# A change to a kernel

A Trainium2 kernel in raw Bass. Each change is traced through the code before it is run; then its result is given, and at the end why.

## The inputs

From the reference program:

~~~python
D_MODEL = 1024
BATCH = 1
SEQ = 256
DEPTH = 2
GRID_W = 64
CTX_LEN = 256
N_MIXERS = 2
N_RET_LAYERS = (DEPTH + 1) // 2
N_DIFF_LAYERS = DEPTH // 2
RET_HEADS = 4
RET_DK = D_MODEL // RET_HEADS
RET_DV = 2 * RET_DK
RET_CHUNK = 128
RET_IN = 2 * RET_HEADS * RET_DK + 3 * RET_HEADS * RET_DV
DIFF_HEADS = 8
DIFF_D = D_MODEL // (2 * DIFF_HEADS)
DIFF_Q_BLOCK = 128
FFN_HIDDEN = ((8 * D_MODEL // 3 + 127) // 128) * 128
CONV_W = 3
ROPE_BASE = 10000.0
EPS = 1e-6
DEPTH_2 = 1
HEAD_DIM = 64
N_HEADS_A = 8
N_HEADS_B = 8
D_A = N_HEADS_A * HEAD_DIM
D_B = N_HEADS_B * HEAD_DIM
N_IDX_HEADS = 8
IDX_DIM = 64
D_RNN = 512
N_RNN_BLOCKS = 8
RNN_BLOCK = D_RNN // N_RNN_BLOCKS
CONV_WIDTH = 4
LRU_C = 8.0
D_FF = 4 * D_MODEL
MOBA_BLOCK = 256
MOBA_TOPK = 3
DSA_MAX_TOPK = 256
Q_BLOCK = 128
N_BUCKETS = 32
MAX_DISTANCE = 128
N_BRANCHES = 3
N_ATTN_HEADS = N_HEADS_A + N_HEADS_B
NEG = -1e30
D_IN = sum(IN_SPLITS)
IN_OFFSETS = tuple(int(o) for o in np.cumsum(IN_SPLITS)[:-1])
def setup_inputs(seed=0):
    out = dict(first_inputs(seed))
    for name, value in second_inputs(seed + 1).items():
        if name != "x":
            out[name + "_2"] = value
    return out
def setup_inputs(seed=0):
    import zlib
    import numpy as np
    out = dict(_drawn_inputs(seed))
    spreads = {}
    factors = {'diff_lq1': 2.963,
     'diff_lk1': 4.29,
     'diff_lq2': 2.922,
     'diff_lk2': 3.953,
     'ffn_conv_b': 5.168,
     'b_r_2': 8.0,
     'b_i_2': 4.522}
    for name, (base, spread) in spreads.items():
        noise = np.random.default_rng([zlib.crc32(name.encode()), seed]).standard_normal(out[name].shape)
        drawn = base * np.exp(spread * noise) if base else spread * noise
        out[name] = __import__('jax').numpy.asarray(drawn.astype(out[name].dtype))
    for name, factor in factors.items():
        out[name] = (out[name] * factor).astype(out[name].dtype)
    return out
~~~

## The kernel

This version passes the check below. Parts that the changes do not touch are left out, as marked.

~~~python
import math
from contextlib import ExitStack
import numpy as np
import concourse.bass as bass
from concourse import mybir
ALU = mybir.AluOpType
ACT = mybir.ActivationFunctionType
AX = mybir.AxisListType
F32 = mybir.dt.float32
F32R = mybir.dt.float32r
BF16 = mybir.dt.bfloat16
P = 128
D = 1024
# ... lines 14 to 18 left out
RH, RDK, RDV = 4, 256, 512
FH = 2816
FT = FH // P
# ... lines 22 to 29 left out
SLOTS = 4
# ... lines 31 to 40 left out
    half = width // 2
# ... lines 42 to 110 left out
    def mark(self, ins, sem):
        ins.then_inc(sem, 1)
        self.n[sem.name] = self.n.get(sem.name, 0) + 1
        self.last = sem
    def settle(self):
        if self.last is not None:
            self.eng.wait_ge(self.last, self.value(self.last))
# ... lines 118 to 125 left out
class Count:
    def __init__(self):
        self.base, self.i, self.per, self.start = 0, None, 0, 0
    def now(self):
        return self.base if self.i is None else self.base + self.i * self.per
    def next(self):
        v = self.now()
        self.base += 1
        return v
# ... lines 135 to 142 left out
def build(nc, a, out):
    ctx = ExitStack()
    with ctx:
        def sb(name, shape, dt=F32):
            return ctx.enter_context(nc.sbuf_tensor(name, shape, dt))
        def sem(name):
            return ctx.enter_context(nc.semaphore(name))
# ... lines 150 to 160 left out
        res = sb("res", [P, 4, D])
# ... lines 162 to 172 left out
        st = sb("st", [P, 72])
# ... lines 174 to 176 left out
        epsc = sb("epsc", [P, 1])
# ... lines 178 to 180 left out
        ps = ctx.enter_context(nc.psum_tensor("ps", [P, 8, 512], F32))
# ... lines 182 to 205 left out
        xn = area(8, 4, D)
        ptmp = area(0, 4, 512)
        gb = area(44, 2, D)
        gn = area(52, D)
        ytmp = area(60, 2, D)
# ... lines 211 to 213 left out
        gated_rows = [area(40, D), area(56, D)]
# ... lines 215 to 262 left out
        main, side = 0, 4
# ... lines 264 to 278 left out
        def tiles_of(nt, part):
            return range(part * nt // 2, (part + 1) * nt // 2)
# ... lines 281 to 283 left out
        ak_hi, ak_lo = sem("ak_hi"), sem("ak_lo")
        unit_used = sem("unit_used")
        turned = sem("turned")
        act_evac = sem("act_evac")
        emptied = sem("emptied")
        act_own = sem("act_own")
        vec_own = sem("vec_own")
# ... lines 291 to 302 left out
        y_rms, y_gated, h_done = sem("y_rms"), sem("y_gated"), sem("h_done")
# ... lines 304 to 309 left out
        x_loaded, ctx_loaded, decay_loaded = sem("x_loaded"), sem("ctx_loaded"), sem("decay_loaded")
        rows_done = sem("rows_done")
# ... lines 312 to 318 stand in the diff
        u_low = sem("u_low")
        gate_loaded = sem("gate_loaded")
# ... lines 321 to 356 left out
        S_RETO = 4 * RH
        S_UP0 = S_RETO + 8
        S_DIF = S_UP0 + 11 + 6
# ... lines 360 to 462 left out
        def _(pe):
            S, G, A = Count(), Count(), Count()
            def open_group():
                half = 4 * (G.base % 2)
                g = G.next()
                if not (isinstance(g, int) and g < 2):
                    pe.wait_ge(emptied, g - 1)
# ... lines 470 to 481 left out
            def step_tokens(tiles, n=512, skip=lambda t: 0, fresh=False):
                hb = open_group()
                for j in units(fresh):
# ... lines 485 to 491 left out
                    mm.then_inc(unit_used, 1)
            def step_features(n, fresh=False):
                hb = open_group()
                for j in units(fresh):
# ... lines 496 to 501 left out
                    mm.then_inc(unit_used, 1)
# ... lines 503 to 515 left out
            def step_down(bank0, tiles, first, last, late=True, kt=None, half=False, src=None, finish=False):
# ... lines 517 to 520 left out
                for p, some in enumerate(passes):
                    for j in range(SLOTS):
# ... lines 523 to 535 left out
                        if p == len(passes) - 1:
                            mm.then_inc(unit_used, 1)
                        elif j == SLOTS - 1:
                            mm.then_inc(rows_done, 1)
# ... lines 540 to 543 left out
            def begin_row():
                if G.next():
                    pe.wait_ge(emptied, G.now() - 1)
            turned_norms = [0]
            def turn_normed(nt):
                halves = [open_group()]
                turned_norms[0] += 1
                def turn(hb, half, part):
                    for b in range(4):
                        for t in tiles_of(nt, part):
                            f = half * 4 + b
                            o = ps[:, hb + b, t * P:(t + 1) * P] if nt == 4 else \
                                ps[:, hb + b // 2, (b % 2) * 256 + t * P:(b % 2) * 256 + (t + 1) * P]
                            mm = pe.transpose(o, xn[:, t, f * P:(f + 1) * P], ident[:, :])
# ... lines 558 to 566 stand in the diff
                                keep_clock(ps[:, halves[0] + 3, 384:TOK], 16)
                            halves.append(open_group())
                        mm = turn(halves[half], half, part)
                        if part:
# ... lines 571 to 577 stand in the diff
            def all_emptied():
                pe.wait_ge(emptied, G.now())
# ... lines 580 to 617 left out
            def dense_tokens(half, passes=((0, 1, 2, 3),), fresh=0):
                G.next()
                base = S.next() * SLOTS
                for x, tiles in enumerate(passes):
                    for j in range(SLOTS):
# ... lines 623 to 630 left out
                        if x == len(passes) - 1:
                            mm.then_inc(unit_used, 1)
# ... lines 633 to 692 left out
            for h in range(RH):
# ... lines 694 to 702 left out
                else:
                    mods_emptied(2 * h - 2)
                    pe.wait_ge(gated, 4 * h - 2)
                    for j in dense_tokens(main):
                        if j == 0:
                            pe.wait_ge(emptied, dense)
# ... lines 709 to 719 left out
                for j in dense_tokens(side):
                    if j == 0:
                        pe.wait_ge(emptied, dense + 1)
# ... lines 723 to 736 left out
                for j in dense_tokens(main):
                    if j == 0:
                        pe.wait_ge(emptied, dense + 2)
# ... lines 740 to 744 left out
                for j in dense_tokens(side):
                    if j == 0:
                        pe.wait_ge(emptied, dense + 3)
# ... lines 748 to 753 left out
            def project_rows(half, part):
                for s in range(RH):
                    x = A.next()
                    base = S.next() * SLOTS
                    for j in range(SLOTS):
# ... lines 759 to 766 left out
                        mm.then_inc(unit_used, 1)
                        yield s, j
            mods_emptied(6)
            pe.wait_ge(gated, 4 * RH - 2)
            last = G.now()
            G.next()
            for s, j in project_rows(main, 0):
                if (s, j) == (0, 0):
                    pe.wait_ge(emptied, last)
                    attend(pb, BWD_READS, (0, 1), side)
                elif (s, j) == (0, 2):
                    pe.wait_ge(gated, 4 * RH - 1)
                    attend(pb, BWD_READS, (2, 3), side)
                elif (s, j) == (1, 1):
                    pe.wait_ge(gated, 4 * RH)
# ... lines 782 to 787 left out
            for s, j in project_rows(side, 1):
                if (s, j) == (2, 0):
                    pe.wait_ge(y_gated, 2)
                    turn_part(4, norm_b[1][0:2], main)
            def dense_features(half, passes=((0, TOK),), fresh=0):
                g = G.next()
                if g != first_up:
                    pe.wait_ge(emptied, g - 1)
                base = S.next() * SLOTS
                for x, (c, n) in enumerate(passes):
                    for j in range(SLOTS):
# ... lines 799 to 807 left out
                        if x == len(passes) - 1:
                            mm.then_inc(unit_used, 1)
# ... lines 810 to 812 left out
            for i in range(11):
                half, other = (main, side) if i % 2 == 0 else (side, main)
                if i == 0:
                    for j in dense_features(half, ((0, SEQ), (SEQ, SEQ)), fresh=3):
                        if j == 2:
                            pe.wait_ge(y_gated, 4)
# ... lines 819 to 826 left out
                for j in dense_features(half):
                    if i in (3, 5, 7, 8) and j == 1:
                        pe.wait_ge(emptied, first_up + i)
# ... lines 830 to 835 left out
            def project(nt, steps, late=True, src=None, half=False, kt=0):
                halves = [open_group() for _ in range(nt // 2)]
# ... lines 838 to 852 left out
            def project_parts(x_half, c_half):
                bank0 = lambda t: (x_half, c_half)[t // 2] + 2 * (t % 2)
                x, base = A.next(), S.next() * SLOTS
                for tiles in ((0, 1), (2, 3)):
                    open_group()
                    for j in range(SLOTS):
# ... lines 859 to 864 left out
                        if tiles[0]:
                            mm.then_inc(unit_used, 1)
# ... lines 867 to 874 left out
                for tiles in ((0, 1), (2, 3)):
                    for j in range(SLOTS):
# ... lines 877 to 882 left out
                        if tiles[0]:
                            mm.then_inc(unit_used, 1)
                        elif j == SLOTS - 1:
                            mm.then_inc(rows_done, 1)
                        yield tiles[0] // 2, j
            for part, j in project_parts(side, main):
                if (part, j) == (1, 2):
                    pe.wait_ge(y_gated, 6)
# ... lines 891 to 893 left out
            def turn_qk(i):
                pe.wait_ge(qk_rot, RH + i + 1)
# ... lines 896 to 903 left out
            def score(i, h, t):
                if (h, t) == (0, 0):
                    pe.wait_ge(dqkt_ready, i + 1)
                    pe.wait_ge(emptied, values_group[0])
# ... lines 908 to 923 left out
            def values(i):
                pe.wait_ge(dpt_ready, 2 * i + 2)
                pe.wait_ge(emptied, values_group[0])
# ... lines 927 to 939 left out
            def project_qk(i):
# ... lines 941 to 945 left out
                else:
                    pe.wait_ge(emptied, g - 2)
# ... lines 948 to 950 left out
                for x, tiles in enumerate(passes):
                    for j in range(SLOTS):
# ... lines 953 to 962 left out
                        if x == len(passes) - 1:
                            mm.then_inc(unit_used, 1)
                        yield SLOTS * x + j
            def project_v(i):
# ... lines 967 to 969 left out
                else:
                    pe.wait_ge(emptied, g - 1)
                for j in units():
# ... lines 973 to 979 left out
                    mm.then_inc(unit_used, 1)
# ... lines 981 to 994 left out
            def project_heads():
# ... lines 996 to 998 left out
                for s in range(2):
                    base = S.next() * SLOTS
                    for half in (range(0, 2), range(2, 4)):
# ... lines 1002 to 1004 left out
                        for z in ((0,), (1,)) if apart else ((0, 1),):
                            for j in half:
# ... lines 1007 to 1013 left out
                                if 1 in z:
                                    mm.then_inc(unit_used, 1)
                                elif j == 3:
                                    mm.then_inc(rows_done, 1)
                                if not apart:
                                    yield k
            for i in range(DH // 2):
                for j in project_qk(i):
                    if i:
                        attend_early(i - 1, j)
                    elif j == 2:
                        pe.wait_ge(y_gated, 8)
# ... lines 1026 to 1055 left out
            def mix_step(kind, n=512, fresh=False):
                g = G.next()
                half = 4 * (g % 2)
                pe.wait_ge(emptied, g - 1)
                for j in units(fresh):
# ... lines 1061 to 1071 left out
                    mm.then_inc(unit_used, 1)
                    yield j, 4 - half
            def other_emptied():
                pe.wait_ge(emptied, G.now() - 1)
# ... lines 1076 to 1211 left out
            def rows_by_tile(half, lh8, ll8, kt, first, last, done):
                base = S.next() * SLOTS
                for t in range(2):
                    for j in range(SLOTS):
# ... lines 1216 to 1220 left out
                        if t:
                            mm.then_inc(unit_used, 1)
# ... lines 1223 to 1263 left out
        def _(act):
# ... lines 1265 to 1269 left out
            def split(size=UNIT, late=None, n=0, units=range(SLOTS)):
                s = W.next() if units[-1] == SLOTS - 1 else W.now()
                if late:
                    A.next()
                for j in units:
                    act.wait_ge(raw_loaded[j], s * 32 + 160)
                    if not (isinstance(s, int) and s == 0):
                        act.wait_ge(unit_used, s * SLOTS + (j - SLOTS + 1))
                    T.mark(act.activation(wh[:, j, 0:size], raw[:, j, 0:size], ACT.Copy), hi_done)
                    if late:
                        T.mark(act.activation(ah[:, j, 0:n], late(j), ACT.Copy), ak_hi)
            def step_full():
# ... lines 1282 to 1284 left out
                act.wait_ge(unit_used, S.next() * SLOTS + SLOTS)
# ... lines 1286 to 1300 left out
            def row_square(src, t, square, root, done):
                T.settle()
                T.mark(act.activation(junk[:, :], src, ACT.Square, scale=float(D) ** -0.5,
                                      accum_out=st[:, square + t:square + t + 1]), act_own)
                T.settle()
                T.mark(act.activation(st[:, root + t:root + t + 1], st[:, square + t:square + t + 1], ACT.Sqrt, bias=epsc[:, 0:1]), done)
            def apply_even(p, j, hb, x, k):
# ... lines 1308 to 1312 left out
                T.mark(act.activation(x[:, f, :], normed_out(hb, f), ACT.Identity, scale=acol[:, k, f:f + 1], bias=shift(k, f)), act_own)
                T.settle()
                act.wait_ge(part_odd, SLOTS * p + j + 1)
                T.mark(act.activation(uh[:, f:f + 2, k * SEQ:(k + 1) * SEQ], x[:, f:f + 2, :], ACT.Copy), part_hi)
            def split_rows(part, s, units):
                W.next() if units[-1] == SLOTS - 1 else None
                step = S_RETO + RH * part + s
                for j in units:
                    act.wait_ge(raw_loaded[j], step * 32 + 160)
                    act.wait_ge(unit_used, step * SLOTS + (j - SLOTS + 1))
# ... lines 1323 to 1328 stand in the diff
                        waits(t)
                    if T.last is not None:
                        T.settle()
                    T.mark(act.activation(junk[:, 0:width], src(t), ACT.Square, scale=float(width) ** -0.5,
                                          accum_out=st[:, cols[0] + t:cols[0] + t + 1]), act_own)
                T.settle()
                n = len(tiles)
                return act.activation(st[:, cols[1] + tiles[0]:cols[1] + tiles[0] + n],
                                      st[:, cols[0] + tiles[0]:cols[0] + tiles[0] + n], ACT.Sqrt, bias=epsc[:, 0:1])
# ... lines 1338 to 1348 stand in the diff
                act.wait_ge(acol_ready, norms[0])
                for half in range(2):
                    hb = group_full()
                    for b, c, f, k in blocks_of(nt, half, 0):
                        T.mark(act.activation(normed_block(nt, half, b, c), ps[:, hb + b, c * 256:(c + 1) * 256],
                                              ACT.Identity, scale=acol[:, k, f:f + 1], bias=shift(k, f)), act_own)
                    T.settle()
                    u, x = parts_of(uh, nt, half)
                    T.mark(act.activation(u[:, 0:2, :], x[:, 0:2, :], ACT.Copy), u_high)
                    halves[0] += 1
                    act.wait_ge(u_half, halves[0])
                    T.mark(act.activation(u[:, 2:4, :], x[:, 2:4, :], ACT.Copy), act_evac)
            def start_late(src, n, done):
                if done:
                    act.wait_ge(emptied, done)
                T.settle()
                A.next()
                for j in range(SLOTS):
                    T.mark(act.activation(ah[:, j, 0:n], src(j), ACT.Copy), ak_hi)
            shift0 = [0]
            halves = [0]
# ... lines 1370 to 1427 left out
            for h in range(RH):
# ... lines 1429 to 1442 left out
                for z in range(2):
                    T.mark(act.activation(dec[:, z, :], kdist[:, z, :], ACT.Exp,
                                          scale=lgt[:, 4, h + 4 * z:h + 4 * z + 1]), (act_own, decay_exp)[z])
# ... lines 1446 to 1482 left out
            act.wait_ge(yt_vec, 2 * RH)
# ... lines 1484 to 1488 left out
            def square_h(n):
                act.wait_ge(h_done, n + 1)
                row_square(res[:, n % 4, :], n % 4, 0, 4, row_rms)
            act.wait_ge(unit_used, (S_RETO + RH) * SLOTS)
# ... lines 1493 to 1511 left out
            def project(source, n, after):
                act.wait_ge(emptied, after)
# ... lines 1514 to 1524 left out
            def rows_full(part):
                if part == 0:
                    projections[0] += 1
                    act.wait_ge(rows_done, projections[0] + 1)
                else:
                    act.wait_ge(unit_used, S.now() * SLOTS)
            def finish_rows(nt):
                halves = [4 * ((par.base + z) % 2) for z in range(nt // 2)]
                par.base += nt // 2
                bank = lambda t: halves[t // 2] + 2 * (t % 2)
# ... lines 1535 to 1544 stand in the diff
            F = Count()
            def read_ffn(ft, n):
                p = par.base % 2
                hb = step_full()
                for m in range(2):
                    T.mark(act.activation(lin[:, p, m, 0:n], ps[:, hb + 2 + m, 0:n], ACT.Identity,
                                          scale=conv_col(n, ft + (FT + m)), bias=conv_col(n, ft + (3 * FT + m))),
                           (act_own, ffn_lin)[m])
                act.wait_ge(ffn_conv, F.next() + 1)
                T.mark(act.activation(lin[:, p, :, 0:n], lin[:, p, :, 0:n], ACT.Silu), act_evac)
            first = par.now()
            for i in range(11):
                if i == 0:
                    act.wait_ge(unit_used, S_UP0 * SLOTS)
# ... lines 1559 to 1577 left out
                    start_late(lambda j: hid[:, j, :], TOK, first + 2)
                    split(units=range(3, 4))
                read_ffn(2 * i, TOK)
# ... lines 1581 to 1586 stand in the diff
            split(units=range(0, 1))
            for n in (4, 5):
# ... lines 1589 to 1594 left out
            act.wait_ge(unit_used, S_DIF * SLOTS)
# ... lines 1596 to 1627 left out
            def rms_values(i):
                for h in range(2):
                    act.wait_ge(dvalued, 2 * i + h + 1)
                    for t in range(2):
                        o = 2 * h + t
                        T.settle()
                        T.mark(act.activation(junk[:, 0:P], ps[:, heads_v + h, t * P:(t + 1) * P], ACT.Square,
                                              scale=st[:, 56 + 2 * o:57 + 2 * o], accum_out=st[:, 16 + o:17 + o]), act_own)
                T.settle()
                T.mark(act.activation(st[:, 20:24], st[:, 16:20], ACT.Sqrt, scale=1.0 / P, bias=epsc[:, 0:1]), drms_done)
            def take_dy(i):
                act.wait_ge(dy_turned, i + 1)
                T.mark(act.activation(ah8[:, 2 * i:2 * i + 2, :], ps[:, heads_v, :].rearrange("p (h n) -> p h n", h=2), ACT.Copy,
                                      scale=lamt[:, 5:6]), dyt_hi)
# ... lines 1642 to 1654 left out
            for i in range(DH // 2):
# ... lines 1656 to 1663 left out
                        take_dprob(i - 1, h, heads_q + 2 * h)
                split(units=range(3, 4))
# ... lines 1666 to 1671 stand in the diff
            take_dy(last)
            S.base += 2
# ... lines 1674 to 1676 left out
            first = par.now()
            with act.Fori(0, 5) as i:
                for c, n in ((W, 2), (S, 2), (par, 2), (F, 2)):
                    c.enter(i, n)
                T.enter(i, {hi_done: 8, act_evac: 2, act_own: 2, ffn_lin: 2})
# ... lines 1682 to 1688 left out
            split(units=range(0, 3))
            start_late(lambda j: hid2[:, j, :], SEQ, first + 2)
# ... lines 1691 to 1696 stand in the diff
            def read_half(dst):
                hb = step_full()
                T.mark(act.activation(dst[:, 0:2, :], ps[:, hb:hb + 2, 0:SEQ], ACT.Copy), act_evac)
            def read_values(dst):
                hb = step_full()
                T.mark(act.activation(dst, ps[:, hb, :], ACT.Copy), act_evac)
            def read_gate(c):
# ... lines 1704 to 1706 left out
                T.mark(act.activation(gates3[c // 2][:, :, c % 2, :], ps[:, hb:hb + 2, :], ACT.Tanh, scale=0.5), act_evac)
# ... lines 1708 to 1754 left out
            for m in range(4):
                T.mark(act.activation(xcv[:, m, :], xcp[:, m, :], ACT.Identity,
                                      scale=gcol[:, CW0 + 12 + m:CW0 + 13 + m], bias=gcol[:, CB0 + m:CB0 + m + 1]),
# ... lines 1758 to 1826 left out
            T.mark(act.activation(lt, lt, ACT.Sqrt), lru_root)
# ... lines 1828 to 1832 left out
            T.mark(act.activation(uh[:, 0:4, SEQ:TOK], gy, ACT.Copy), yc_hi)
# ... lines 1834 to 1841 left out
            take_merged(1, 4 - half)
            par.base += 2
# ... lines 1844 to 1855 stand in the diff
                hb = step_full()
                T.mark(act.activation(hid3[:, ds(k, 4), :], ps[:, hb:hb + 4, 0:SEQ], ACT.Relu), act_evac)
            first = par.now()
# ... lines 1859 to 1870 left out
            act.wait_ge(emptied, par.now())
# ... lines 1872 to 1886 left out
        def _(vec):
# ... lines 1888 to 1890 left out
            def split(size=UNIT, late=None, n=0, units=range(SLOTS)):
                s = W.next() if units[-1] == SLOTS - 1 else W.now()
                x = A.next() if late else None
                for j in units:
                    vec.wait_ge(hi_done, s * SLOTS + (j + 1))
                    T.mark(vec.tensor_tensor(wl[:, j, 0:size], raw[:, j, 0:size], wh[:, j, 0:size], ALU.subtract), lo_done)
                    if late:
                        vec.wait_ge(ak_hi, x * SLOTS + (j + 1))
                        T.mark(vec.tensor_tensor(al[:, j, 0:n], late(j), ah[:, j, 0:n], ALU.subtract), ak_lo)
            def step_full():
# ... lines 1901 to 1903 left out
                vec.wait_ge(unit_used, S.next() * SLOTS + SLOTS)
# ... lines 1905 to 1911 left out
            def tick(sem):
                T.settle()
                T.mark(vec.memset(spare[:, :], 0.0), sem)
# ... lines 1915 to 1932 left out
            def sum_unit(u):
# ... lines 1934 to 1938 left out
                for c in range(2):
                    o, w = sums[q][:, c, :], aring[:, u % 2, :]
                    if k:
                        ins = vec.scalar_tensor_tensor(out=o, in0=w, scalar=c32[:, k, c:c + 1], in1=o, op0=ALU.mult, op1=ALU.add)
# ... lines 1943 to 1959 left out
            def own(ins):
                T.mark(ins, vec_own)
                T.settle()
# ... lines 1963 to 1986 left out
            def split_rows(part, s, units):
                a = A.next() if units[-1] == SLOTS - 1 else A.now()
                w = W.next() if units[-1] == SLOTS - 1 else W.now()
# ... lines 1990 to 1995 left out
            def norm_rows(nt, part, early=()):
                tiles = tiles_of(nt, part)
                rms_parts[0] += 1
                if early:
                    split(units=early)
                vec.wait_ge(rms_done, rms_parts[0])
# ... lines 2002 to 2009 stand in the diff
                    if scale0 is None:
                        ins = vec.tensor_copy(acol[:, k, :], gcol[:, gain0:gain0 + 8])
                    else:
                        ins = vec.scalar_tensor_tensor(out=acol[:, k, :], in0=mcols(k, scale0, 8), scalar=1.0,
# ... lines 2014 to 2019 stand in the diff
                        T.mark(vec.tensor_scalar(normed_block(nt, half, b, c), ps[:, hb + b, c * 256:(c + 1) * 256],
                                                 acol[:, k, f:f + 1],
                                                 mcols(k, scale0 - 8 + f, 1) if scale0 is not None else 0.0,
                                                 ALU.mult, ALU.add), u_half if (b, c, f, k) == mine[-1] else vec_own)
# ... lines 2024 to 2026 left out
                    vec.wait_ge(u_high, highs[0])
                    T.mark(vec.tensor_tensor(low[:, 0:2, :], x[:, 0:2, :], u[:, 0:2, :], ALU.subtract), u_low)
# ... lines 2029 to 2034 stand in the diff
                vec.wait_ge(decay_loaded, 32)
                own(vec.tensor_copy(lgt[:, 0, 8:12], gcol[:, LAM0:LAM0 + 4]))
# ... lines 2037 to 2040 left out
                own(vec.tensor_scalar(s, e, 2.0, None, ALU.add))
                own(vec.reciprocal(s, s))
                own(vec.tensor_tensor(s, e, s, ALU.mult))
                own(vec.tensor_tensor(e, s, s, ALU.mult))
                own(vec.tensor_scalar(q, e, 1.0 / 17, None, ALU.mult))
                for n in (15, 13, 11, 9, 7, 5, 3):
                    own(vec.scalar_tensor_tensor(out=q, in0=q, scalar=1.0 / n, in1=e, op0=ALU.add, op1=ALU.mult))
                own(vec.scalar_tensor_tensor(out=q, in0=q, scalar=1.0, in1=s, op0=ALU.add, op1=ALU.mult))
                own(vec.tensor_scalar(s, lgt[:, 0, :], 0.0, None, ALU.min))
                T.mark(vec.scalar_tensor_tensor(out=lgt[:, 4, :], in0=q, scalar=-2.0, in1=s, op0=ALU.mult, op1=ALU.add), lg_ready)
# ... lines 2051 to 2212 left out
            vec.wait_ge(yt_act, 2 * RH)
# ... lines 2214 to 2230 left out
            def take_gates(nt, dmas):
                if gates[0] == 0:
                    vec.wait_ge(x_loaded, 32)
                    vec.wait_ge(ctx_loaded, 32)
                gates[0] += 16 * dmas
# ... lines 2236 to 2261 stand in the diff
                seqs = n // SEQ
                vec.wait_ge(ffn_lin, F.next() + 1)
                views = [(lin[:, p, m, 0:n].rearrange("p (s n) -> p s n", s=seqs),
                          ps[:, hb + 2 + m, 0:n].rearrange("p (s n) -> p s n", s=seqs)) for m in range(2)]
                for tap in (0, 2):
                    for m, (x, g) in enumerate(views):
                        o, i_ = (x[:, :, 1:SEQ], g[:, :, 0:SEQ - 1]) if tap == 0 else (x[:, :, 0:SEQ - 1], g[:, :, 1:SEQ])
                        T.mark(vec.scalar_tensor_tensor(out=o, in0=i_, scalar=conv_col(n, ft + (tap * FT + m)),
                                                        in1=o, op0=ALU.mult, op1=ALU.add),
                               ffn_conv if (tap, m) == (2, 1) else vec_own)
                    if tap == 0:
                        T.settle()
# ... lines 2274 to 2295 stand in the diff
            normalise_row(5, 1, norm_b[1][1])
            split_rows(1, 1, range(2, 4))
# ... lines 2298 to 2301 left out
            split()
            S.base += 2 * RH
# ... lines 2304 to 2312 stand in the diff
                    split()
                elif i < 8:
# ... lines 2315 to 2335 left out
                    split(units=range(3, 4))
                read_ffn(2 * i, TOK)
# ... lines 2338 to 2353 stand in the diff
            apply_part(5, main, norm_b[0], 1, 0)
            par.base += 2
            vec.wait_ge(kdif_loaded, 16)
            vec.wait_ge(lam_loaded, 64)
            for z in range(2):
                own(vec.tensor_tensor(lamq[:, z, :], lamq[:, z, :], lamq[:, 2 + z, :], ALU.mult))
                T.mark(vec.tensor_reduce(lamt[:, z:z + 1], lamq[:, z, :], AX.X, ALU.add), (vec_own, lam_dots)[z])
            vec.wait_ge(lam_exp, 1)
            own(vec.tensor_tensor(lamt[:, 4:5], lamt[:, 3:4], lamt[:, 2:3], ALU.subtract))
            own(vec.tensor_scalar(lamt[:, 4:5], lamt[:, 4:5], -LAM_INIT, None, ALU.add))
            own(vec.tensor_scalar(lamt[:, 5:6], gcol[:, SUB0:SUB0 + 1], 1.0 - LAM_INIT, None, ALU.mult))
# ... lines 2365 to 2706 left out
            tick(emptied)
            par.base += 1
            def add_plain(part):
                hb = 4 * (par.base % 2)
                if part == 0:
                    plain[0] += 1
                    vec.wait_ge(rows_done, 3 + plain[0])
                else:
                    vec.wait_ge(unit_used, S.now() * SLOTS)
                    par.next()
                T.settle()
                r2 = res[:, part, :].rearrange("p (c n) -> p c n", c=2)
                T.mark(vec.tensor_tensor(r2, r2, ps[:, hb + 2 * part:hb + 2 * part + 2, :], ALU.add), h_ready)
# ... lines 2720 to 2722 left out
            for part in range(2):
                add_plain(part)
# ... lines 2725 to 2731 stand in the diff
                step_full()
                act_read()
                v = hid3[:, ds(k, 4), :]
                T.mark(vec.tensor_tensor(v, v, v, ALU.mult), emptied)
            with vec.Fori(0, 3) as i:
                for c, n in ((W, 2), (S, 2), (par, 2), (E, 2)):
                    c.enter(i, n)
                T.enter(i, {lo_done: 8, emptied: 2})
# ... lines 2740 to 2758 left out
            for t in range(2):
                add_plain(t)
                vec.wait_ge(rms_done, rms_parts[0] + 1 + t)
# ... lines 2762 to 2765 left out
        def _(pool):
# ... lines 2767 to 2773 left out
            def load_residual():
                pool.dma_start(res[:, 0:2, :], a["x"][0].rearrange("(t p) n -> p t n", p=P)).then_inc(x_loaded, 16)
                pool.dma_start(res[:, 2:4, :], a["ctx"][0].rearrange("(t p) n -> p t n", p=P)).then_inc(ctx_loaded, 16)
# ... lines 2777 to 2781 left out
            pool.memset(epsc[:, :], EPS).then_inc(eps_set, 1)
# ... lines 2783 to 2791 left out
            def load_gates(l, conds, part, gain):
                for c in range(conds):
                    pool.dma_start(gb[:, c, :], mods[l, c, part * D:(part + 1) * D].unsqueeze(0).to_broadcast([P, D])).then_inc(gate_loaded, 16)
# ... lines 2795 to 2812 left out
            for z, name in enumerate(("ret_decay_f", "ret_decay_b")):
                pool.dma_start(lgt[:, 0, 4 * z:4 * z + 4], a[name].to_broadcast([P, RH])).then_inc(decay_loaded, 16)
            pool.dma_start(kret, a["k_ret"]).then_inc(const_loaded, 16)
            pool.dma_start(kdif[:, :], a["k_dif"]).then_inc(kdif_loaded, 16)
            for u in range(8 * len(MODS)):
# ... lines 2818 to 2822 left out
                if u == 57:
                    pool.wait_ge(unit_used, (S_RETO + 2) * SLOTS)
# ... lines 2825 to 2827 left out
                if u == 61:
                    pool.wait_ge(unit_used, S_UP0 * SLOTS + 1)
# ... lines 2830 to 2835 left out
            pool.wait_ge(unit_used, S_DIF * SLOTS + 1)
            load_gates(1, 1, 2, 1)
            pool.wait_ge(unit_used, S_UP1 * SLOTS + 1)
            load_gates(1, 1, 5, 3)
            pool.wait_ge(unit_used, S_MIX * SLOTS + 1)
# ... lines 2841 to 2852 left out
            pool.wait_ge(unit_used, S_MUP * SLOTS + 1)
# ... lines 2854 to 2872 left out
~~~

## The check

Each version is built for the chip and then run in the instruction-level simulator with its race detector on. The run must end, and the outputs must be finite and agree with the reference within bounds. A version can fail by a data race, a semaphore race, a deadlock, NaN or inf, wrong values, a read of memory that it has not written, or a refusal by the build. The simulator fills memory that was never written with NaN and refuses most reads of bytes that still belong to an earlier tile.

## Change 1, to the kernel above

~~~diff
--- before.py
+++ after.py
@@ -312,7 +312,7 @@
         h_ready = sem("h_ready")
         rms_done = sem("rms_done")
         rstd_ready = sem("rstd_ready")
-        xn_act, xn_vec = sem("xn_act"), sem("xn_vec")
+        xn_vec = sem("xn_vec")
         acol_ready = sem("acol_ready")
         u_half = sem("u_half")
         u_high = sem("u_high")
@@ -558,9 +558,8 @@
                     return mm
                 for part in range(2):
                     for t in tiles_of(nt, part):
-                        v, x = (vec_turned, act_turned)[t % 2], (xn_vec, xn_act)[t % 2]
-                        v[0] += 1
-                        pe.wait_ge(x, v[0])
+                        vec_turned[0] += 1
+                        pe.wait_ge(xn_vec, vec_turned[0])
                     for half in range(2):
                         if half and not part:
                             if turned_norms[0] > 0:
@@ -571,7 +570,7 @@
                             mm.then_inc(turned, 1)
                     if not part and turned_norms[0] > 0:
                         keep_clock(ps[:, halves[0] + 3, 384:TOK], 10)
-            vec_turned, act_turned = [0], [0]
+            vec_turned = [0]
             def keep_clock(o, n):
                 for _ in range(n):
                     pe.matmul(o, ident[:, :], ident[:, :], start=True, stop=True)
@@ -1323,6 +1322,9 @@
                     T.mark(act.activation(wh[:, j, :], raw[:, j, :], ACT.Copy), hi_done)
                     o = part * SEQ
                     T.mark(act.activation(ah[:, j, o:o + SEQ], yt[:, 4 * s + j, o:o + SEQ], ACT.Copy), ak_hi)
+            def roots_next():
+                T.settle()
+                T.mark(act.activation(st[:, 71:72], epsc[:, 0:1], ACT.Sqrt), act_own)
             def rms(tiles, src, width, cols, waits=None):
                 for t in tiles:
                     if waits:
@@ -1338,11 +1340,9 @@
             def norm_rows(nt, part):
                 tiles = tiles_of(nt, part)
                 rms_parts[0] += 1
+                if rms_parts[0] > 1:
+                    act.wait_ge(rstd_ready, rms_parts[0] - 1)
                 T.mark(rms(tiles, lambda t: res[:, t, :], D, (0, 4)), rms_done)
-                act.wait_ge(rstd_ready, rms_parts[0])
-                for t in tiles:
-                    if t % 2:
-                        T.mark(act.activation(xn[:, t, :], res[:, t, :], ACT.Copy, scale=st[:, 8 + t:9 + t]), xn_act)
             rms_parts = [0]
             def prep(nt):
                 norms[0] += 1
@@ -1535,10 +1535,10 @@
                 for part in range(2):
                     rows_full(part)
                     T.mark(rms(tiles_of(nt, part), lambda t: ps[:, bank(t):bank(t) + 2, :], D, (0, 4)), act_evac)
-                    if part:
-                        split()
+                    split(units=range(part, part + 1))
                     wait_residual(part)
                     norm_rows(nt, part)
+                split(units=range(2, SLOTS))
             def wait_residual(part):
                 act.wait_ge(h_ready, 2 * projections[0] - 1 + part)
             projections = [0]
@@ -1581,6 +1581,7 @@
             project(lambda k: hid[:, k, :], TOK, par.now())
             shift0[0] = 0
             layer[0] = 1
+            roots_next()
             act.wait_ge(rows_done, 1)
             for t in range(2):
                 square_y(t, side)
@@ -1666,6 +1667,7 @@
                 take_v(i)
             last = DH // 2 - 1
             attend_early(last, UNIT)
+            roots_next()
             for h in range(2):
                 take_dprob(last, h, heads_v + 2 * h)
             rms_values(last)
@@ -1691,6 +1693,7 @@
             split(units=range(3, 4))
             read_ffn(20, SEQ)
             project(lambda k: hid2[:, k, :], SEQ, par.now())
+            roots_next()
             finish_rows(2)
             shift0[0] = None
             prep(2)
@@ -1844,12 +1847,12 @@
             split()
             S.base += 2
             par.next()
+            roots_next()
             for part in range(2):
                 rows_full(part)
-                if part:
-                    split()
                 wait_residual(part)
                 norm_rows(2, part)
+                split(units=range(2 * part, 2 * part + 2))
             prep(2)
             def read_hidden(k):
                 split()
@@ -2002,8 +2005,7 @@
                 T.mark(vec.reciprocal(st[:, 8 + tiles[0]:9 + tiles[-1]], st[:, 4 + tiles[0]:5 + tiles[-1]]), rstd_ready)
                 T.settle()
                 for t in tiles:
-                    if t % 2 == 0:
-                        T.mark(vec.tensor_scalar(xn[:, t, :], res[:, t, :], st[:, 8 + t:9 + t], None, ALU.mult), xn_vec)
+                    T.mark(vec.tensor_scalar(xn[:, t, :], res[:, t, :], st[:, 8 + t:9 + t], None, ALU.mult), xn_vec)
             rms_parts, highs = [0], [0]
             def prep(nt, gain0, scale0):
                 for k in range(nt // 2):
@@ -2014,6 +2016,8 @@
                                                        in1=gcol[:, gain0:gain0 + 8], op0=ALU.add, op1=ALU.mult)
                     T.mark(ins, acol_ready if k == nt // 2 - 1 else vec_own)
                 for half in range(2):
+                    if half:
+                        split(units=range(2, 3))
                     hb = group_full()
                     mine = blocks_of(nt, half, 1)
                     for b, c, f, k in mine:
@@ -2029,6 +2033,7 @@
                     tick(emptied)
                     act_read()
                     T.mark(vec.tensor_tensor(low[:, 2:4, :], x[:, 2:4, :], u[:, 2:4, :], ALU.subtract), u_low)
+                split(units=range(3, 4))
             layer[0] = 0
             A = Count()
             def log_sigmoid():
@@ -2236,26 +2241,26 @@
                 vec.wait_ge(gate_loaded, gates[0])
                 for k in range(nt // 2):
                     T.mark(vec.tensor_tensor(gb[:, k, :], gb[:, k, :], gn, ALU.mult), vec_own)
+            finishes = [0]
             def finish_rows(nt):
-                halves = [4 * ((par.base + z) % 2) for z in range(nt // 2)]
-                par.base += nt // 2
-                for part in range(2):
-                    tiles = tiles_of(nt, part)
+                half = 4 * (par.base % 2)
+                par.next()
+                finishes[0] += 1
+                for t in range(2):
+                    if t == 0:
+                        vec.wait_ge(rows_done, finishes[0] + 1)
+                    else:
+                        vec.wait_ge(unit_used, S.now() * SLOTS)
+                    b, y = half + 2 * t, ytmp[:, t, :]
+                    T.settle()
+                    own(vec.tensor_tensor(y.rearrange("p (c n) -> p c n", c=2), ps[:, b:b + 2, :],
+                                          gb[:, 0, :].rearrange("p (c n) -> p c n", c=2), ALU.mult))
                     act_read()
+                    T.mark(vec.reciprocal(st[:, 8 + t:9 + t], st[:, 4 + t:5 + t]), (vec_own, emptied)[t])
                     T.settle()
-                    T.mark(vec.reciprocal(st[:, 8 + tiles[0]:9 + tiles[-1]], st[:, 4 + tiles[0]:5 + tiles[-1]]), vec_own)
-                    T.settle()
-                    for t in tiles:
-                        b = halves[t // 2] + 2 * (t % 2)
-                        T.mark(vec.scalar_tensor_tensor(out=ytmp[:, t % 2, :].rearrange("p (c n) -> p c n", c=2), in0=ps[:, b:b + 2, :],
-                                                        scalar=st[:, 8 + t:9 + t],
-                                                        in1=gb[:, t // 2, :].rearrange("p (c n) -> p c n", c=2),
-                                                        op0=ALU.mult, op1=ALU.mult), emptied if t % 2 else vec_own)
-                    T.settle()
-                    T.mark(vec.tensor_tensor(res[:, tiles[0]:tiles[-1] + 1, :], res[:, tiles[0]:tiles[-1] + 1, :],
-                                             ytmp[:, tiles[0] % 2:tiles[-1] % 2 + 1, :], ALU.add), h_ready)
-                    norm_rows(nt, part, range(2) if part else ())
-                split(units=range(2, SLOTS))
+                    T.mark(vec.scalar_tensor_tensor(out=res[:, t, :], in0=y, scalar=st[:, 8 + t:9 + t], in1=res[:, t, :],
+                                                    op0=ALU.mult, op1=ALU.add), h_ready)
+                    norm_rows(nt, t, range(t, t + 1))
             def read_ffn(ft, n):
                 p = par.base % 2
                 hb = step_full()
@@ -2274,22 +2279,26 @@
                 act_read()
                 dst = hid if n == TOK else hid2
                 T.mark(vec.tensor_tensor(dst[:, ds(ft, 2), :], lin[:, p, :, 0:n], ps[:, hb:hb + 2, 0:n], ALU.mult), emptied)
-            def gate_row(n, half):
-                vec.wait_ge(y_rms, n + 1)
-                t = n % 4
-                own(vec.reciprocal(st[:, 48 + t:49 + t], st[:, 44 + t:45 + t]))
-                b, x = half + 2 * (t % 2), gated_rows[t % 2]
-                T.mark(vec.scalar_tensor_tensor(out=x.rearrange("p (c n) -> p c n", c=2), in0=ps[:, b:b + 2, :],
-                                                scalar=st[:, 48 + t:49 + t],
-                                                in1=gb[:, t // 2, :].rearrange("p (c n) -> p c n", c=2),
-                                                op0=ALU.mult, op1=ALU.mult), y_gated)
-                T.settle()
-                T.mark(vec.tensor_tensor(res[:, t, :], res[:, t, :], x, ALU.add), h_done)
+            def gate_pair(n, half, full):
+                vec.wait_ge(*full)
+                T.settle()
+                for z in range(2):
+                    t = n % 4 + z
+                    b, x = half + 2 * z, gated_rows[z]
+                    T.mark(vec.tensor_tensor(x.rearrange("p (c n) -> p c n", c=2), ps[:, b:b + 2, :],
+                                             gb[:, t // 2, :].rearrange("p (c n) -> p c n", c=2), ALU.mult), vec_own)
+                T.settle()
+                for z in range(2):
+                    t = n % 4 + z
+                    vec.wait_ge(y_rms, n + z + 1)
+                    T.mark(vec.reciprocal(st[:, 48 + t:49 + t], st[:, 44 + t:45 + t]), y_gated)
+                    T.settle()
+                    T.mark(vec.scalar_tensor_tensor(out=res[:, t, :], in0=gated_rows[z], scalar=st[:, 48 + t:49 + t], in1=res[:, t, :],
+                                                    op0=ALU.mult, op1=ALU.add), h_done)
+                tick(emptied)
             take_gates(4, 3)
             split_rows(1, 0, range(4))
-            gate_row(0, main)
-            gate_row(1, main)
-            tick(emptied)
+            gate_pair(0, main, (unit_used, (S_RETO + RH) * SLOTS))
             split_rows(1, 1, range(0, 1))
             normalise_row(4, 0, norm_b[1][0])
             split_rows(1, 1, range(1, 2))
@@ -2304,9 +2313,7 @@
             par.base += 2
             for i in range(11):
                 if i == 0:
-                    gate_row(2, side)
-                    gate_row(3, side)
-                    tick(emptied)
+                    gate_pair(2, side, (unit_used, S_UP0 * SLOTS))
                     for t in range(2, 4):
                         normalise_row(4 + t, t, norm_b[1][t])
                     apply_part(3, side, norm_b[0], 1, 24)
@@ -2338,16 +2345,12 @@
             layer[0] = 1
             scales(32, 8)
             project(lambda k: hid[:, k, :], TOK, 4, 3)
-            gate_row(4, side)
-            gate_row(5, side)
-            tick(emptied)
+            gate_pair(4, side, (rows_done, 1))
             for t in range(2):
                 normalise_row(8 + t, t, norm_b[1][t])
             split(units=range(0, 3))
             apply_part(4, side, norm_b[0], 0, 0)
-            gate_row(6, main)
-            gate_row(7, main)
-            tick(emptied)
+            gate_pair(6, main, (unit_used, S_DIF * SLOTS))
             for t in range(2, 4):
                 normalise_row(8 + t, t, norm_b[1][t])
             split(units=range(3, 4))
@@ -2725,7 +2728,6 @@
                 if part:
                     tick(emptied)
                 norm_rows(2, part, range(2) if part else ())
-            split(units=range(2, SLOTS))
             prep(2, MLPG0, None)
             def read_hidden(k):
                 split()
~~~

### Trace

1. The hunks in order.
- The semaphore `xn_act` goes, and `turn_normed` waits only on `xn_vec`.
- ScalarE gains `roots_next`, a Sqrt from `epsc` into `st[:, 71:72]`, placed at four sites.
- ScalarE `norm_rows` stops writing odd `xn` tiles and waits for `rstd_ready` one part late.
- ScalarE `finish_rows` and the part loop before the last `prep(2)` split weight units piecewise.
- VectorE `norm_rows` writes every `xn` tile, and `prep` gains `split` of units 2 and 3.
- VectorE `finish_rows` multiplies PSUM by `gb` into `ytmp` before `act_read()`, then scales by the reciprocal.
- `gate_row` becomes `gate_pair(n, half, full)`, which reads PSUM before `y_rms`. The trailing `split(units=range(2, SLOTS))` is removed.

2. `xn_vec` counts. For `nt == 2`, `tiles_of` gives (0) and (1). VectorE marks `xn_vec` once per tile, and PE waits for 1, then 2. The next norm needs 3 and 4. The old code sent tile 1 through `xn_act`; both ends moved together.

3. Could the `xn` tile 1 write overtake an old reader? VectorE waits `rms_done` for that part. ScalarE settles before that root, so its earlier reads are complete. The former PE transposes were seen complete through `group_full` in the previous `prep`. Closed.

4. `rstd_ready`. On the first part ScalarE skips the wait. On part 2 it waits for 1, which VectorE gives after `rms_done` 1. Could the Sqrt overwrite `st[:, 4+t]` unread? Part 0 uses column 4 and part 1 column 5. Inside one part, ScalarE writes column 4+t for the projection, VectorE reads it, settles and marks `h_ready`, and `wait_residual` precedes the second write. Across norms `acol_ready` and `u_half` follow the old reciprocal.

5. Units in `finish_rows`. ScalarE runs evac 0, split 0, `wait_residual`, rms 0, evac 1, split 1, rms 1, splits 2 and 3, `prep`. VectorE runs add 0, split 0, rstd 0, add 1, split 1, rstd 1, then `prep` half 0, split 2, half 1, split 3. Is there a cycle? VectorE add 0 needs `act_evac`, which is given before split 0. Split 0 on ScalarE needs `unit_used` at 4s-3, the first unit of the previous step's last pass, and PE reaches it without these operands. `hi_done` for units 2 and 3 is raised before ScalarE enters `prep`. No cycle shows.

6. `W` counts. Both engines advance `W` only when `units[-1] == 3`. ScalarE advances once, in `range(2, SLOTS)`; VectorE once, in `split(units=range(3, 4))`. In the section of the last `prep(2)` ScalarE splits (0,1) and then (2,3); VectorE splits (0,1) early in part 1, then 2 and 3 in `prep`. The removed split is replaced exactly. PE needs both transpose halves before the next dense step, and neither half needs unit 2 or 3. VectorE's half 0 `tick(emptied)` comes before split 2.

7. The wait for the projection rows. VectorE uses `finishes[0] + 1`, giving 2 and 3; ScalarE uses `projections[0] + 1`, the same. `add_plain` starts at 3 + 1 = 4, consistent. Tile 1 waits `unit_used` at `S.now() * SLOTS`. Whether VectorE's `S` already includes the projection depends on left-out lines; `add_plain` uses the same form.

8. `finish_rows` arithmetic and release. (ps·gb)·r + res equals the old (ps·r)·gb + res up to rounding. `own` settles the PSUM read and `act_read()` covers the square, so `emptied` on the tile 1 reciprocal follows both readers. The second `settle` makes `st[:, 8+t]` visible to the scalar operand. Both SBUF tensor inputs start at partition 0, and only one PSUM input is taken.

9. `gate_pair` full conditions. The calls wait `(S_RETO + RH) * SLOTS`, `S_UP0 * SLOTS`, `rows_done` 1 and `S_DIF * SLOTS`. S_UP0 = S_RETO + 8, so tiles 2 and 3 are complete at the second. ScalarE's visible waits are the same four values. Rows for tiles 0 and 1 are written in the pass that raises `rows_done`. Matmuls complete in order, so the PSUM data is final.

10. What does `y_gated` now promise? It sits on the reciprocal, after a `settle` over both PSUM products. PE waits for 2, 4, 6 and 8, the second of each pair; that one follows `y_rms` n+2, so ScalarE's squares are done too. The banks may be rewritten.

11. Could Pool reload `gb` under the product? It waits for `S_DIF * SLOTS + 1`. PE waits `y_gated` 8 at j == 2 of `project_qk(0)`; if the two-pass form holds there, unit 0's increment comes only in the later pass. The products were settled before `y_gated` 8. The pass list is left out, but the semaphore now promises no less about `gb` than before.

12. `gated_rows` and `ytmp` are written earlier, before `y_rms` or `act_evac`. With area units of 1 KiB, rows at 40 and 56 miss `gb` (44 to 52), `gn` (52 to 56) and `ytmp` (60 to 68). Other aliases are left out. PE's completed projection orders the producers of its operands.

13. PSUM reads side by side. After `full`, VectorE reads banks b and b+1 while ScalarE squares the same tile; `finish_rows` does the same before `act_read()`. Nothing orders the two. The Trainium skill's PSUM page says ScalarE and VectorE reads of one bank and quadrant at once raise `PSUM_COLLISION`, reads against reads included. Old `gate_row` waited `y_rms` first. On the chip this is a real hazard. In the check it fails only if the detector counts two reads as a bank conflict; memory values and orderings against writes stay sound.

14. `roots_next`. `st` has 72 columns, so 71 is in bounds; printed uses reach 62. `epsc` was filled by Pool long before. It settles first and marks `act_own`, which the following settles count. Whether a left-out line uses column 71 is not visible.

15. Weighing. Counts, slots and releases close. The riskiest new access is the VectorE PSUM read in `gate_pair`: `vec.wait_ge(*full)` orders it after PE's write, and the later `y_rms` wait orders the release. Its overlap with ScalarE's read is the main route to a failure, as a bank conflict, if read pairs are counted. The forecast is a pass, with B as the alternative.

Verdict before the run: it passes the check (chance of passing: 66 in 100).

### Result

The version failed with a data race.

~~~text
PsumBankConflict: PSUM bank conflict (core 0): DVE READ(ps) and the earlier Activation READ(ps) both use PSUM bank 0, partitions 0-31, and nothing orders them: the earlier instruction is Activation instruction #233 and engine DVE is only synchronized with Activation instructions through #232.
Prior Instruction I-10005 : ACT Activation wait:S[ak_hi]>=20 out=[dt.bfloat16@junk_set:[[1024, 128], [1, 1024]], dt.float32@st_set+40:[[72, 128], [1, 1]]] in=[dt.float32@ps_set:[[4096, 128], [1, 1024]], 0, 0.03125, 0] func=ActivationFunctionType.Square  update:S[act_own]++1
Current Instruction I-12721 : DVE TensorTensor wait:S[ak_lo]>=20 out=[dt.float32@arena_set+10240:[[20224, 128], [1, 1024]]] in=[dt.float32@ps_set:[[4096, 128], [1, 1024]], dt.float32@arena_set+11264:[[20224, 128], [1, 1024]]] op=AluOpType.mult  update:S[vec_own]++1
~~~

## Trying a fix

Step 13 found it: in `gate_pair`, DVE TensorTensor I-12721 reads `ps` bank 0 beside Activation #233's Square I-10005, DVE being synchronised through #232. Each product needs its tile's `y_rms` wait; the product in `finish_rows` likewise needs `act_read()` first.

~~~diff
--- before.py
+++ after.py
@@ -2253,8 +2253,8 @@
                         vec.wait_ge(unit_used, S.now() * SLOTS)
                     b, y = half + 2 * t, ytmp[:, t, :]
+                    act_read()
                     T.settle()
                     own(vec.tensor_tensor(y.rearrange("p (c n) -> p c n", c=2), ps[:, b:b + 2, :],
                                           gb[:, 0, :].rearrange("p (c n) -> p c n", c=2), ALU.mult))
-                    act_read()
                     T.mark(vec.reciprocal(st[:, 8 + t:9 + t], st[:, 4 + t:5 + t]), (vec_own, emptied)[t])
                     T.settle()
@@ -2286,10 +2286,8 @@
                     t = n % 4 + z
                     b, x = half + 2 * z, gated_rows[z]
+                    vec.wait_ge(y_rms, n + z + 1)
                     T.mark(vec.tensor_tensor(x.rearrange("p (c n) -> p c n", c=2), ps[:, b:b + 2, :],
                                              gb[:, t // 2, :].rearrange("p (c n) -> p c n", c=2), ALU.mult), vec_own)
-                T.settle()
-                for z in range(2):
-                    t = n % 4 + z
-                    vec.wait_ge(y_rms, n + z + 1)
+                    T.settle()
                     T.mark(vec.reciprocal(st[:, 48 + t:49 + t], st[:, 44 + t:45 + t]), y_gated)
                     T.settle()
~~~

Each PSUM product now follows the root of its own tile, and that root follows the square, so the two reads are ordered. Tile 1 uses other banks, and handling one tile at a time keeps the old order of `y_rms` and `h_done`. Each `y_gated` still follows a settled product, and `act_read()` is still called once per tile. The remaining risk is a second fault in the changed splits, the `S` count or left-out aliases, which the first conflict may have hidden. Chance of passing: 77 in 100.

The patched version passed the check.

The run confirms that waiting for `y_rms` before each product in `gate_pair` removes the conflict, in a simulator and not on a chip. This cures the fault. It gives up each product's overlap with its own tile's square and root. The reordered products and the direct add into `res` stay. The `finish_rows` hunk mends the second place, but no run tested it alone. That the `y_rms` mark follows the square, and that `act_read()` waits for the root of its own tile, rests on left-out lines.

## Why change 1 failed

The deciding rule is in the message and on the Trainium skill's PSUM page: two engines on one bank and quadrant must be ordered, reads against reads included. Before the change, `gate_row` waited for `y_rms` and `finish_rows` called `act_read()` ahead of its PSUM read. A chip is exposed too: that page measured `PSUM_COLLISION` and wrong data for overlapping reads by these two engines. This kernel on a chip: not run.

The trace in hindsight. Step 13 found the exact pair and then discounted it: "it fails only if the detector counts two reads as a bank conflict". Step 15 repeated this and forecast a pass. That read pairs might be exempt was assumed without support, and the page cited in step 13 includes reads against reads.

Step 15 named the overlap as the main route to a failure, but set beside it two waits that do not bear on it. One orders the read after TensorE's write, the other orders the release; neither separates the two reads.

Step 13's second place, `finish_rows`, has the same shape: the product stood before `act_read()`. The message does not name it, so a failure there is likely but was not shown.

Among the recounts that hold are step 2 on `xn_vec`, step 5 on `4s-3` and step 6 on the weight units.

To carry over. When a change moves a PSUM read ahead of the wait on another engine's result, check whether that wait was also what kept the two engines off one bank and quadrant. A shared wait on TensorE's completion does not order two readers, and read against read counts as a conflict.
